# A change to a kernel

A Trainium2 kernel in raw Bass. Each change is traced through the code before it is run; then its result is given, and at the end why.

## The inputs

From the reference program:

~~~python
D_MODEL = 1024
BATCH = 1
SEQ = 256
DEPTH = 1
GRID_W = 64
CTX_LEN = 256
EPS = 1e-6
N_MOD = 6
SGU_WIDTH = 1024
SGU_CHUNK = 128
SGU_GROUPS = 8
SGU_GROUP_DIM = SGU_WIDTH // SGU_GROUPS
GLA_HEADS = 4
GLA_KEY_DIM = D_MODEL // 2
GLA_VAL_DIM = D_MODEL
GLA_HEAD_K = GLA_KEY_DIM // GLA_HEADS
GLA_HEAD_V = GLA_VAL_DIM // GLA_HEADS
GLA_RANK = 16
GLA_GATE_NORMALIZER = 16.0
GLA_CHUNK = 64
D_FF = 2816
CONV_K = 3
IN_SPLITS = (SGU_WIDTH, SGU_WIDTH, GLA_KEY_DIM, GLA_VAL_DIM, D_MODEL, D_MODEL, GLA_KEY_DIM, GLA_VAL_DIM, 2 * GLA_RANK)
D_IN = sum(IN_SPLITS)
OFF_KVG = sum(IN_SPLITS[:6])
DEPTH_2 = 2
N_MIXERS = 2
N_META = 16
GDN_HEADS = 8
GDN_HEAD_DIM = 128
GDN_WIDTH = GDN_HEADS * GDN_HEAD_DIM
GDN_CONV = 4
CHUNK = 64
META_PAD = (-N_META) % CHUNK
SC_WIDTH = D_MODEL
SC_CONV = 3
FFN_CONV = 3
N_LAYERS_A = (DEPTH_2 + 1) // 2
N_LAYERS_B = DEPTH_2 // 2
ALPHA = (2.0 * DEPTH_2) ** 0.25
BETA_INIT = (8.0 * DEPTH_2) ** -0.25
LN_EPS = 1e-5
RMS_EPS = 1e-6
L2_EPS = 1e-6
def setup_inputs(seed=0):
    out = dict(first_inputs(seed))
    for name, value in second_inputs(seed + 1).items():
        if name != "x":
            out[name + "_2"] = value
    return out
def setup_inputs(seed=0):
    import zlib
    import numpy as np
    out = dict(_drawn_inputs(seed))
    spreads = {}
    factors = {'c_ctx': 3.712,
     'b_ada': 4.296,
     'sgu_ln_g': 7.745,
     'sgu_ln_b': 64.0,
     'sgu_b': 3.903,
     'gla_b2': 8.0,
     'gla_norm_g': 4.202,
     'ffn_conv_b': 8.0,
     'a_norm_2': 22.965}
    for name, (base, spread) in spreads.items():
        noise = np.random.default_rng([zlib.crc32(name.encode()), seed]).standard_normal(out[name].shape)
        drawn = base * np.exp(spread * noise) if base else spread * noise
        out[name] = __import__('jax').numpy.asarray(drawn.astype(out[name].dtype))
    for name, factor in factors.items():
        out[name] = (out[name] * factor).astype(out[name].dtype)
    return out
~~~

## The kernel

This version passes the check below. Parts that the changes do not touch are left out, as marked.

~~~python
from contextlib import ExitStack
import numpy as np
import concourse.bass as bass
from concourse import mybir
F32 = mybir.dt.float32
F32R = mybir.dt.float32r
I32 = mybir.dt.int32
ALU = mybir.AluOpType
ACT = mybir.ActivationFunctionType
ds = bass.ds
P = 128
D = 1024
KD = D // P
N1 = 256
META = 16
N2 = META + N1
FF = 2816
KF = FF // P
HG, DK, DV = 4, 128, 256
RANK = 16
GC = 64
GRID = 64
HN = 8
# ... lines 24 to 26 left out
CHUNKS = [(0, 128), (128, 128), (256, 16)]
# ... lines 28 to 54 left out
def bass_two_blocks(nc, a, out):
    ctx = ExitStack()
    with ctx:
        base = nc.sbuf_base + (-nc.sbuf_base) % 64
        where = [base]
        def at(name, shape, offset, dt=F32):
            return nc.alloc_sbuf_tensor_at(name, shape, dt, offset=offset)
# ... lines 62 to 74 left out
        ident = sb("ident", [P, P])
        averages = sb("averages", [P, 4, P])
        over_d, over_dv, over_dh, ones = (averages[:, i] for i in range(4))
# ... lines 78 to 100 left out
        sq = sb("sq", [P, KD, N2])
        arena = where[0]
# ... lines 103 to 163 left out
        qkv = at("qkv", [P, 24, N2], arena)
        ksq = at("ksq", [P, HN, N2], arena + 26112)
        qg = at("qg", [P, HN, N2], arena + 34816)
        sz = at("sz", [P, HN, N2], arena + 43520)
        osq2 = at("osq2", [P, HN, N2], arena)
        convc = at("convc", [P, 4, N2], arena + 43520)
        on = at("on", [P, HN, N2], arena + 52224)
        conva = at("conva", [P, 4, N2], arena + 52224)
        s2 = at("s2", [P, HN, P], arena + 60928)
        sel = at("sel", [HN, HN, P], arena + 65024)
        tok = at("tok", [HN, 10, N2], arena + 69120)
# ... lines 175 to 180 stand in the diff
        pick = at("pick", [P, HN, HN], arena + 82240)
        cb = []
        for c, (_, cn) in enumerate(CHUNKS):
            B = {}
            if c < 2:
# ... lines 186 to 203 left out
        banks = [ctx.enter_context(nc.psum_tensor(f"bank{i}", [P, 512], F32)) for i in range(8)]
# ... lines 205 to 207 left out
        hi_ready, lo_ready, unit_used, banks_free = sems("hi_ready lo_ready unit_used banks_free")
# ... lines 209 to 231 left out
        conv4_seq, conv4_done, conv4_act = sems("conv4_seq conv4_done conv4_act")
        ba_done, tok_act, gcum_ready, tok_ready, tokx_done, toks_ready = sems(
            "ba_done tok_act gcum_ready tok_ready tokx_done toks_ready")
        qsq_ready, qss_done, qstd_ready, bc_done, bc_used = sems("qsq_ready qss_done qstd_ready bc_done bc_used")
# ... lines 236 to 241 left out
        onorm_sq, onorm_done, onorm_ms, onorm_std, onorm_r, ob2_done, on_used, sz_ready = sems(
            "onorm_sq onorm_done onorm_ms onorm_std onorm_r ob2_done on_used sz_ready")
        out_ready, stored = sems("out_ready stored")
        RMS_CTX, RMS_X, RMS_F, RMS_END, LN0 = 0, 1, 2, 3, 4
        S_X, S_GU, S_O, S_MERGED, S_F, S_H, S_ON, S_LN0, S_LN1, S_U, S_LN2 = range(11)
        whole = (a_hi, a_lo)
        half0 = (a_hi[:, :, 0:N1], a_lo[:, :, 0:N1])
# ... lines 249 to 254 stand in the diff
        G_ROWS, K_TOK, K_K, K_Q, V_TOK = range(5)
        def stage_banks(c, stage):
            b = 4 + 2 * ((5 * c + stage) % 2)
            return (b, b + 1)
        INV = [(0, (1, 2)), (3, (4, 5)), (6, (7,))]
# ... lines 260 to 270 left out
        def _(sp):
# ... lines 272 to 278 left out
            small(ident[:], a["ident"], first_in)
# ... lines 280 to 380 left out
        def _(pool):
# ... lines 382 to 384 left out
            pool.sem_inc(banks_free, SLOTS)
# ... lines 386 to 404 left out
            pool.wait_ge(pre_used, K_K + 1)
            pool.tensor_tensor(uu, mt, levels[:, 0].unsqueeze(1).broadcast_to([P, HN, P]), ALU.mult).then_inc(uu_pool, 1)
            pool.wait_ge(uu_pool, 1)
            pool.tensor_tensor(uu, ident[:].unsqueeze(1).broadcast_to([P, HN, P]), uu, ALU.subtract).then_inc(uu_pool, 1)
# ... lines 409 to 419 left out
        def _(pe):
            mm = nc.tensor.matmul
            def three(dst, pairs):
                n = 0
                last = 3 * len(pairs) - 1
# ... lines 425 to 441 left out
            def lin(name, n, ops, split=None, to=None, its=None, tiles=None):
                u0, t0 = UNIT0[name], TILE0[name]
                if to:
                    gather_first(to)
                def tile(it, s):
                    pe.wait_ge(lo_ready, it * 4 + (u0 + s + 1))
                    pe.wait_ge(banks_free, it * 4 + (t0 + s + 1))
                    m = 0
                    for k in range(KD):
                        if s == 0 and split is not None:
                            pe.wait_ge(split_ready, 8 * split + k + 1)
                        for w_, x_ in ((w_hi, ops[0]), (w_hi, ops[1]), (w_lo, ops[0])):
                            ins = mm(banks[s][:, 0:n], w_[:, s, k], x_[:, k, 0:n], start=(m == 0), stop=(m == 3 * KD - 1))
                            m += 1
                    ins.then_inc(unit_used, 1)
                    if to and s >= 2:
                        for i in ((0, 1), (2,))[s - 2]:
                            gather(to, it * 4 + i)
                if tiles:
                    for t in range(*tiles):
                        tile(t // SLOTS, t % SLOTS)
                    return
                with pe.Fori(*(its or (0, TILES_OF[name] // 4))) as it:
                    for s in range(SLOTS):
                        tile(it, s)
            def lin_tokens(name, tiles, pair=None):
                u0, t0 = UNIT0[name], TILE0[name]
                def two(it, s):
                    pe.wait_ge(lo_ready, it * 4 + (u0 + s + 2))
                    pe.wait_ge(banks_free, it * 4 + (t0 + s + 2))
                    for t in range(tiles):
                        dst = banks[s + t * 2 // tiles][:, 256 * (t % (tiles // 2)):][:, 0:256] \
                            .rearrange("p (u m) -> p u m", u=2)
                        tk = slice(t * P, t * P + P)
# ... lines 476 to 488 left out
            def down(i, n, to):
# ... lines 490 to 492 left out
                with pe.Fori(0, 2) as it:
                    for j in range(4):
                        pe.wait_ge(banks_free, it * 4 + (t0 + j + 1))
# ... lines 496 to 561 left out
            def scores(d):
# ... lines 563 to 569 left out
                for blk in range(2):
                    e, l = GC * d, GC * (1 - d)
                    tk = slice(blk * P, (blk + 1) * P)
# ... lines 573 to 590 left out
            def states(d):
                pe.wait_ge(kt_ready, 4 * d + 4)
                pe.wait_ge(banks_free, out_of("w_v"))
# ... lines 594 to 603 left out
            def outputs():
# ... lines 605 to 607 left out
                for blk in range(2):
                    for hh in range(HG):
                        for half in range(2):
                            c0, col = ((hh % 2) * 2 + half) * P, hh * DV + half * P
# ... lines 612 to 649 left out
            for b in range(2):
                pe.wait_ge(osq_ready, b + 1)
                for hh in (2 * b, 2 * b + 1):
                    for half in range(2):
                        ins = mm(banks[4 + b][:, (hh % 2) * N1:(hh % 2 + 1) * N1], over_dv, osq[:, hh, half],
# ... lines 655 to 665 left out
            lin("a_in", N2, whole, S_H, its=(0, 6))
            pe.wait_ge(gdn_in, 96)
            for j in range(2):
                for k in range(KD):
                    ins = mm(banks[6 + j][0:HN, 0:N2], wba[:, k, j * HN:(j + 1) * HN], h[:, k],
                             start=(k == 0), stop=(k == KD - 1))
                ins.then_inc(ba_done, 1)
            def head_rows(bank, src, n0, n1, done):
                for hh in range(HN):
                    ins = mm(banks[bank][0:HN, n0:n1], pick[:, hh], src[:, hh, n0:n1], start=(hh == 0), stop=(hh == HN - 1))
# ... lines 676 to 703 stand in the diff
                            pe.wait_ge(vb_ready, last_c + 1)
                        else:
                            pe.wait_ge(pre_used, 4 * last_c + last + 1)
                    for heads, dst in octet(stage_banks(c, stage), P if stage in (K_TOK, V_TOK) else cn, cn):
                        for i in range(4):
                            hh = heads.start + i
                            if stage == G_ROWS:
                                ins = mm(dst[:, i], sel[:, hh, 0:cn], tok[:, 1, tk], start=True, stop=True)
                            elif stage in (K_TOK, V_TOK):
                                ins = nc.tensor.transpose(dst[:, i], qkv[:, (8 if stage == K_TOK else 16) + hh, tk], ident[:])
                            else:
# ... lines 715 to 725 stand in the diff
                    for i in range(heads.stop - heads.start):
                        ins = nc.tensor.transpose(dst[:, i], cb[c][src][0:cn, heads.start + i], ident[0:cn, 0:cn])
                ins.then_inc(dst_sem, 1)
            def wait_flip(n):
                pe.wait_ge(u_ready_act, n + 1)
# ... lines 731 to 737 left out
            for lv in range(1, LOG2P):
                now = [c for c in range(3) if (lv, c) in STEP]
                before = {c: STEP[lv - 1, c] if lv > 1 else None for c in now}
                for c in now:
                    cn, B, i = CHUNKS[c][1], cb[c], STEP[lv, c]
# ... lines 743 to 747 left out
                    for heads, dst in octet((INV[c][0],), cn // 2, cn):
                        for hh in range(HN):
                            ins = mm(dst[:, hh].rearrange("p (n b) -> p n b", b=2 ** lv), B[f"ml{lv % 2}"][0:cn, hh],
                                     firsts(B["tt"][0:cn], lv)[:, hh], start=True, stop=True)
                    ins.then_inc(y_done, 1)
                for c in now:
                    cn, B, i = CHUNKS[c][1], cb[c], STEP[lv, c]
# ... lines 755 to 757 left out
                    for heads, dst in octet((INV[c][0],), cn // 2, cn):
                        for hh in range(HN):
                            ins = mm(dst[:, hh], B["uu"][0:cn, hh], B["yy"][0:cn, hh], start=True, stop=True)
# ... lines 761 to 765 left out
            def w_t(c):
                cn, B = CHUNKS[c][1], cb[c]
                if c == 2:
                    pe.wait_ge(wt_ready, 1)
                for heads, dst in octet((4, 5), cn, P):
                    for i in range(4):
                        hh = heads.start + i
                        ins = mm(dst[:, i], B["kbeg"][0:cn, hh], B["uu"][0:cn, hh], start=True, stop=True)
                ins.then_inc(wt_done, 1)
            for c, (c0, cn) in enumerate(CHUNKS):
                B, tk = cb[c], slice(c0, c0 + cn)
# ... lines 777 to 782 stand in the diff
                        hh = heads.start + i
                        ins = mm(dst[:, i], B["uu"][0:cn, hh], B["vb"][0:cn, hh], start=True, stop=(c == 0))
                        if c:
                            ins = mm(dst[:, i], B["tt"][:, hh], s2[:, hh], start=False, stop=True)
                ins.then_inc(vn_done, 1)
                if c < 2:
# ... lines 789 to 795 stand in the diff
                    pe.wait_ge(ov_taken, c)
                if c < 2:
                    for heads, dst in octet((6, 7), P, P):
                        for i in range(4):
                            hh = heads.start + i
                            ins = mm(dst[:, i], B["kdc"][0:cn, hh], vnew[0:cn, hh], start=True, stop=True)
                for heads, dst in octet((2, 3), cn, P):
                    for i in range(4):
                        hh = heads.start + i
                        ins = mm(dst[:, i], vnew[0:cn, hh], B["qkd"][0:cn, hh], start=True, stop=(c == 0))
                        if c:
                            ins = mm(dst[:, i], s2[:, hh], qg[:, hh, tk], start=False, stop=True)
                ins.then_inc(ov_done, 1)
            pe.wait_ge(onorm_sq, 3)
            head_rows(5, osq2, N1, N2, onorm_done)
            pe.wait_ge(onorm_r, 1)
            for i in range(4):
                if i >= 2:
                    pe.wait_ge(on_used, i - 1)
                for j in range(2):
                    ins = mm(banks[6 + i % 2][:, j * N1:(j + 1) * N1], sel[:, 2 * i + j], tok[:, 5, 0:N1], start=True, stop=True)
# ... lines 817 to 825 stand in the diff
            down(1, N2, mean("down1"))
            ln_norm(LN0 + 1)
            lin("b_cx", N2, whole, S_LN1)
            lin("b_b", N2, whole)
            lin("b_out", N2, (u_hi, u_lo), S_U, mean("b_out"))
            ln_norm(LN0 + 2)
            lin("up2", N2, whole, S_LN2)
# ... lines 833 to 835 left out
        def _(act):
            act_n = [0]
            def link(ins):
                act_n[0] += 1
                ins.then_inc(act_seq, 1)
                act.wait_ge(act_seq, act_n[0])
            def fn(out_, in_, f, **kw):
                return nc.scalar.activation(out_, in_, f, **kw)
            def round_unit(u, s):
                act.wait_ge(landed[s], u * 4 + 16 - 4 * s)
                fn(w_hi[:, s], w_raw[:, s], ACT.Copy).then_inc(hi_ready, 1)
            def lin(name, evac, its=None, after=None):
                u0 = UNIT0[name]
                with act.Fori(*(its or (0, TILES_OF[name] // 4))) as it:
                    for s in range(SLOTS):
                        act.wait_ge(unit_used, it * 4 + (u0 + s + 1))
                        if evac is not None:
                            evac(it * 4 + s, s)
                        round_unit(it * 4 + (u0 + s + 4), s)
                        if after is not None:
                            after(it * 4 + s)
# ... lines 857 to 885 left out
            def square_after(name):
                def after(t):
                    act.wait_ge(banks_free, t + (TILE0[name] + 5))
                    fn(sq[:, ds(t, 1), 0:N1], x[:, ds(t, 1)], ACT.Square).then_inc(sq_ready, 1)
                return after
            def root(i, n, e):
                act.wait_ge(ms_ready, i + 1)
                c0, bank = (N1, 4) if i == RMS_CTX else (0, 5)
                fn(rstd[:, c0:c0 + n], banks[bank][:, 0:n], ACT.Sqrt, bias=eps6[:, e:e + 1]).then_inc(std_ready, 1)
# ... lines 895 to 899 left out
            for k in range(KD):
                fn(sq[:, k, 0:N1], ctxt[:, k], ACT.Square).then_inc(sq_ready, 1)
# ... lines 902 to 906 left out
            def mod_rows(j):
# ... lines 908 to 910 left out
                fn(modrow[:, j % 2], banks[6 + j % 2][0:2, :], ACT.Copy).then_inc(modrow_ready, 1)
# ... lines 912 to 932 left out
            fn(wlr_hi[:], wlr[:], ACT.Copy).then_inc(wlr_ready, 1)
            lin("w_k", lambda t, s: fn(k1[:, ds(t, 1)], banks[s][:, :].unsqueeze(1), ACT.Copy).then_inc(banks_free, 1))
            def units(name, evac, a_, b_):
                u0 = UNIT0[name]
                for u in range(a_, b_):
                    act.wait_ge(unit_used, u0 + u + 1)
                    evac(u, u % SLOTS)
                    round_unit(u0 + u + 4, u % SLOTS)
            act.wait_ge(lr_done, 1)
            fn(lrs[:], banks[6][0:96, :], ACT.Copy).then_inc(lr_hi, 1)
            act.wait_ge(w2_in, 96)
            fn(w2s[:], w2[:], ACT.Copy).then_inc(w2_ready, 1)
            act.wait_ge(c_in, 16)
            fn(csil[:], csil[:], ACT.Silu).then_inc(csil_ready, 1)
            lin("w_q", lambda t, s: fn(q1[:, ds(t, 1)], banks[s][:, 0:N1].unsqueeze(1), ACT.Copy, scale=DK ** -0.5)
                .then_inc(banks_free, 1))
# ... lines 949 to 952 left out
            def evac_v(t, s):
                if s % 2 == 0:
                    return
                for b, dst in ((s - 1, vx), (s, vc)):
                    fn(dst[:, :, (t - 1) * P:(t + 1) * P], banks[b][:, :].rearrange("p (t m) -> p t m", t=2), ACT.Copy) \
                        .then_inc(banks_free, 1)
            def evac_vs(t, s):
                if s % 2 == 0:
                    return
                for b in range(2):
                    fn(vs[:, b, (t - 1) * P:(t + 1) * P], banks[s - 1 + b][:, 0:2 * P], ACT.Gelu).then_inc(banks_free, 1)
            def evac_u(t, s):
                fn(gu[:, t], banks[s][:, 0:N1], ACT.Gelu).then_inc(banks_free, 1)
            def evac_r(t, s):
                fn(sr[:, t], banks[s][:, 0:N1], ACT.Silu).then_inc(banks_free, 1)
            def powers(d):
# ... lines 969 to 971 left out
                last = flat[:, :, :, GC - 1] if d == 0 else flat[:, :, :, 0]
                fn(dec[:, d], last, ACT.Exp, scale=1 / 16).then_inc(exps_ready, 1)
# ... lines 974 to 976 left out
            def keys(d, blks):
                for blk in blks:
# ... lines 979 to 981 left out
                    fn(spare_hi[:, 2 * blk:2 * blk + 2], banks[4 + blk % 2][:, :].rearrange("p (h k) -> p h k", h=2),
                       ACT.Copy).then_inc(kt_ready, 1)
# ... lines 984 to 1030 left out
            lin("w_ga", lambda t, s: fn(ga[:, ds(t, 1)], banks[s][:, 0:N1].unsqueeze(1), ACT.Sigmoid).then_inc(banks_free, 1))
            lin("w_gb", lambda t, s: fn(gb[:, ds(t, 1)], banks[s][:, 0:N1].unsqueeze(1), ACT.Sigmoid).then_inc(banks_free, 1))
            split(S_O, half0[0], o1[:].rearrange("p h v t -> p (h v) t"), ob_ready, 0)
            lin("w_br_a", None)
            def round_merged(t):
                act.wait_ge(merged, t + 1)
                fn(half1[0][:, ds(t, 1)], gb[:, ds(t, 1)], ACT.Copy).then_inc(split_hi, 1)
# ... lines 1038 to 1041 left out
            def ffn(i, n, f, w_center, bias):
# ... lines 1043 to 1048 left out
                def tiles(it, first):
                    for p in range(2):
# ... lines 1051 to 1059 left out
                        fn(cbuf[:, p, 0:n], banks[s][:, 0:n], ACT.Identity, **kw).then_inc(banks_free, 1)
# ... lines 1061 to 1064 left out
                        fn(vbuf[:, p, 0:n], banks[s + 1][:, 0:n], ACT.Copy).then_inc(banks_free, 1)
# ... lines 1066 to 1079 left out
            def qkv_tiles(it, first):
                for s in range(SLOTS):
                    act.wait_ge(unit_used, it * 4 + (u0 + s + 1))
                    if not first:
                        act.wait_ge(conv4_act, it * 4 + (s - 3))
                    fn(conva[:, s], banks[s][:, 0:N2], ACT.Copy)
                    fn(convc[:, s], banks[s][:, 0:N2], ACT.Copy, scale=pv[:, ds(it * 4 + (PV["a_conv"] + 3 * 24 + s), 1)]) \
                        .then_inc(banks_free, 1)
                    round_unit(it * 4 + (u0 + s + 4), s)
            def qkv_activate(it):
                for s in range(SLOTS):
                    act.wait_ge(conv4_done, it * 4 + (s + 1))
                    fn(qkv[:, ds(it * 4 + s, 1)], convc[:, s].unsqueeze(1), ACT.Silu).then_inc(conv4_act, 1)
# ... lines 1093 to 1097 left out
            fn(ksq[:], qkv[:, 8:16], ACT.Square).then_inc(qsq_ready, 1)
            qkv_activate(5)
            fn(sq[:], qkv[:, 0:8], ACT.Square).then_inc(qsq_ready, 1)
            act.wait_ge(gdn_in, 96)
            act.wait_ge(ba_done, 2)
            fn(tok[:, 0], banks[6][0:HN, 0:N2], ACT.Sigmoid).then_inc(tok_act, 1)
            fn(tok[:, 1], banks[7][0:HN, 0:N2], ACT.Identity, bias=hb[:, 1:2]).then_inc(tok_act, 1)
            fn(hb[:, 2:3], hb[:, 0:1], ACT.Exp).then_inc(tok_act, 1)
            act.wait_ge(tok_act, 2)
            link(fn(tok[:, 5], tok[:, 1], ACT.Abs))
            link(fn(tok[:, 5], tok[:, 5], ACT.Exp, scale=-1.0))
            fn(tok[:, 5], tok[:, 5], ACT.Ln, bias=1.0).then_inc(tok_act, 1)
            def evac_z(t, s):
                fn(sz[:, t - 24], banks[s][:, 0:N2], ACT.Copy).then_inc(banks_free, 1)
            def length(j):
                act.wait_ge(qss_done, j + 1)
                fn(tok[:, 7 - j], banks[4 + j][0:HN, 0:N2], ACT.Sqrt, bias=eps6[0:HN, 0:1]).then_inc(qstd_ready, 1)
            act.wait_ge(conv4_act, 24)
            length(0)
            units("a_in", evac_z, 24, 25)
            act.wait_ge(gcum_ready, 1)
# ... lines 1119 to 1132 stand in the diff
                act.wait_ge(pre_used, 4 * c + G_ROWS + 1)
                fn(cb[c]["dd"][0:cn], cb[c]["dd"][0:cn], ACT.Exp).then_inc(dcy_exp, 1)
            def values(c):
                cn = CHUNKS[c][1]
                act.wait_ge(pre_done, 5 * c + V_TOK + 1)
                for heads, src in octet(stage_banks(c, V_TOK), P, cn):
                    for i in range(4):
# ... lines 1140 to 1148 stand in the diff
                values(c)
            act.wait_ge(banks_free, out_of("a_in"))
            fn(sz[:], sz[:], ACT.Silu).then_inc(sz_ready, 1)
            def flipped(c, dst, n):
                cn = CHUNKS[c][1]
                act.wait_ge(ut_done, n + 1)
                heads, src = octet(INV[c][1], cn, cn)[0]
                fn(cb[c][dst][0:cn, heads], src, ACT.Copy).then_inc(u_ready_act, 1)
            for c in range(3):
                flipped(c, "tt", c)
            for lv in range(1, LOG2P):
                now = [c for c in range(3) if (lv, c) in STEP]
                for c in now:
                    cn = CHUNKS[c][1]
                    act.wait_ge(y_done, STEP[lv, c] + 1)
                    _, src = octet((INV[c][0],), cn // 2, cn)[0]
                    fn(cb[c]["yy"][0:cn], src, ACT.Copy).then_inc(y_ready, 1)
                for c in now:
                    flipped(c, "uu", 3 + STEP[lv, c])
            def norm_root(j, tk):
                act.wait_ge(onorm_ms, j + 1)
                fn(tok[:, 5, tk], tok[:, 5, tk], ACT.Sqrt, bias=eps6[0:HN, 0:1], scale=1 / P).then_inc(onorm_std, 1)
            nc.scalar.preload_act_table(ACT.Sqrt)
            for c, (c0, cn) in enumerate(CHUNKS):
                act.wait_ge(vn_done, c + 1)
                heads, src = octet((0, 1), P, cn)[0]
                fn(vnews[c][0:cn, heads], src, ACT.Copy).then_inc(vnew_act, 1)
# ... lines 1176 to 1188 left out
                fn(osq2[:, :, c0:c0 + cn], on[:, :, c0:c0 + cn], ACT.Square).then_inc(onorm_sq, 1)
            norm_root(1, slice(N1, N2))
            act.wait_ge(on_used, 5)
            for k in range(KD):
                fn(a_hi[:, k, 0:N2], on[:, k], ACT.Copy).then_inc(split_hi, 1)
            lin("a_out", None)
            def ln(i):
                for k in range(KD):
                    act.wait_ge(cent_ready, 8 * (i - LN0) + k + 1)
                    fn(sq[:, k], h[:, k], ACT.Square).then_inc(sq_ready, 1)
# ... lines 1199 to 1206 left out
            with act.Fori(0, 4) as it:
                for s in range(SLOTS):
                    act.wait_ge(unit_used, it * 4 + (u0 + s + 1))
                    act.wait_ge(p_used, it * 2 + (s // 2 + 1))
                    fn((abuf if s % 2 == 0 else vbuf)[:, s // 2], banks[s][:, 0:N2], ACT.Copy).then_inc(banks_free, 1)
                    round_unit(it * 4 + (u0 + s + 4), s)
            def round_u(t):
                act.wait_ge(banks_free, t + (TILE0["b_b"] + 5))
                fn(u_hi[:, ds(t, 1)], ucv[:, ds(t, 1)], ACT.Copy).then_inc(split_hi, 1)
# ... lines 1216 to 1224 left out
        def _(dve):
            v = nc.vector
            dve_n = [0]
            def link(ins):
                dve_n[0] += 1
                ins.then_inc(dve_seq, 1)
                dve.wait_ge(dve_seq, dve_n[0])
# ... lines 1232 to 1285 left out
            mid, last = slice(2 * RANK, 4 * RANK), slice(4 * RANK, 6 * RANK)
# ... lines 1287 to 1289 left out
            v.tensor_tensor(w2s[last], w2[last], w2s[last].bitcast(F32), ALU.subtract).then_inc(w2_split, 1)
# ... lines 1291 to 1316 left out
            def differences(d):
                flat = ebuf[:, d].rearrange("p h (c t) -> p (h c) t", t=GC)
                last = (flat[:, :, GC - 1:GC] if d == 0 else flat[:, :, 0:1]).broadcast_to([P, HG * 8, GC])
# ... lines 1320 to 1367 left out
            def layer_norm_stats():
                dve.wait_ge(banks_free, out_of("w_vs"))
# ... lines 1370 to 1378 left out
            dve.wait_ge(banks_free, out_of("w_v"))
# ... lines 1380 to 1403 left out
            dve.wait_ge(banks_free, out_of("w_u"))
# ... lines 1405 to 1420 left out
            dve.wait_ge(banks_free, out_of("w_r"))
# ... lines 1422 to 1436 left out
            def lin(name, take):
                u0 = UNIT0[name]
                with dve.Fori(0, TILES_OF[name] // 4) as it:
                    for s in range(SLOTS):
                        dve.wait_ge(unit_used, it * 4 + (u0 + s + 1))
                        take(it * 4 + s, s)
# ... lines 1443 to 1450 left out
            lin("w_br_a", lambda t, s: v.tensor_tensor(ga[:, ds(t, 1)], banks[s][:, 0:N1].unsqueeze(1), ga[:, ds(t, 1)],
                                                       ALU.mult).then_inc(banks_free, 1))
            def merge(t, s):
                v.tensor_tensor(gb[:, ds(t, 1)], banks[s][:, 0:N1].unsqueeze(1), gb[:, ds(t, 1)], ALU.mult) \
                    .then_inc(banks_free, 1)
                dve.wait_ge(banks_free, t + (TILE0["w_br_b"] + 5))
# ... lines 1457 to 1459 left out
            def residual(name, j, dst, gains):
                def take(t, s):
                    v.scalar_tensor_tensor(x[:, ds(t, 1)], banks[s][:, 0:N1].unsqueeze(1), mod[:, 0, ds(t + j * KD, 1)],
                                           x[:, ds(t, 1)], ALU.mult, ALU.add).then_inc(banks_free, 1)
                    dve.wait_ge(banks_free, t + (TILE0[name] + 5))
# ... lines 1465 to 1470 left out
            def ffn(i, n, taps):
                t0, j0, nt = TILE0[f"up{i}"], KF * i, len(taps)
                c0 = conv_links[0]
                conv_links[0] += KF * (nt - 1)
                with dve.Fori(0, KF // 2) as it:
                    for m, (w, to, frm) in enumerate(taps):
                        for p in range(2):
                            if m == 0:
                                dve.wait_ge(banks_free, it * 4 + (t0 + 2 * p + 5))
                            else:
                                dve.wait_ge(conv_seq, it * (2 * (nt - 1)) + (c0 + 2 * (m - 1) + p + 1))
# ... lines 1482 to 1513 left out
            t0 = TILE0["a_in"]
            with dve.Fori(0, 6) as it:
                for m in range(3):
                    for s in range(SLOTS):
                        if m == 0:
                            dve.wait_ge(banks_free, it * 4 + (t0 + s + 5))
                        else:
                            dve.wait_ge(conv4_seq, it * 8 + (4 * (m - 1) + s + 1))
                        dst = convc[:, s, 3 - m:N2]
                        v.scalar_tensor_tensor(dst, conva[:, s, 0:N2 - 3 + m],
# ... lines 1524 to 1529 stand in the diff
            dve.wait_ge(tok_act, 4)
            link(v.scalar_tensor_tensor(tok[:, 5], tok[:, 1], 0.0, tok[:, 5], ALU.max, ALU.add))
            link(v.tensor_scalar(tok[:, 5], tok[:, 5], hb[:, 2:3], -1.0, ALU.mult, ALU.mult))
            link(v.tensor_tensor_scan(tok[:, 1], tokm[:], tok[:, 5], 0.0, ALU.mult, ALU.add))
            for ci, (c0, cn) in enumerate(CHUNKS):
                ins = v.tensor_copy(glast[:, ci:ci + 1], tok[:, 1, c0 + cn - 1:c0 + cn])
            link(ins)
            for ci, (c0, cn) in enumerate(CHUNKS):
                ins = v.tensor_scalar(tok[:, 3, c0:c0 + cn], tok[:, 1, c0:c0 + cn], glast[:, ci:ci + 1], -1.0,
                                      ALU.subtract, ALU.mult)
            ins.then_inc(gcum_ready, 1)
            dve.wait_ge(tok_act, 7)
            dve.wait_ge(qstd_ready, 1)
# ... lines 1543 to 1554 stand in the diff
                dd = B["dd"][0:cn]
                def staged(stage, width):
                    dve.wait_ge(pre_done, 5 * c + stage + 1)
                    return octet(stage_banks(c, stage), width, cn)
                def each_head(stage):
                    return [(h0.start + i, src[:, i]) for h0, src in staged(stage, cn) for i in range(4)]
                def per_token(j, hh):
                    return toks[0:cn, c, j, hh:hh + 1]
                def per_tokens(j, heads, n_):
                    return toks[0:cn, c, j, heads].unsqueeze(2).broadcast_to([cn, heads.stop - heads.start, n_])
                for hh, src in each_head(G_ROWS):
# ... lines 1566 to 1581 stand in the diff
                dve.wait_ge(pre_used, 4 * c + K_K + 1)
                v.tensor_tensor(uu, mt, levels[0:cn, 0, 0:cn].unsqueeze(1).broadcast_to([cn, HN, cn]), ALU.mult) \
                    .then_inc(uu_dve, 1)
                dve.wait_ge(uu_dve, 2 * c - 1)
                v.tensor_tensor(uu, ident[0:cn, 0:cn].unsqueeze(1).broadcast_to([cn, HN, cn]), uu, ALU.subtract) \
                    .then_inc(uu_dve, 1)
            dve.wait_ge(qstd_ready, 2)
            link(v.reciprocal(tok[:, 6], tok[:, 6]))
            link(v.tensor_scalar(tok[:, 6], tok[:, 6], 128 ** -0.5, None, ALU.mult))
            link(v.tensor_tensor(tok[:, 9], tok[:, 6], tok[:, 6], ALU.mult))
            def flipped(c, dst, n_):
                if c == 2:
                    return
                cn = CHUNKS[c][1]
# ... lines 1596 to 1600 left out
            for lv in range(1, LOG2P):
                now = [c for c in range(3) if (lv, c) in STEP]
                for c in now:
                    cn = CHUNKS[c][1]
# ... lines 1605 to 1611 left out
            def gated_outputs(chunks, tk):
                dve.wait_ge(onorm_sq, chunks)
                dve.wait_ge(sz_ready, 1)
                link(v.scalar_tensor_tensor(on[:, :, tk], on[:, :, tk], col("a_norm", 0), sz[:, :, tk], ALU.mult, ALU.mult))
            for c, (_, cn) in enumerate(CHUNKS):
# ... lines 1617 to 1625 left out
                else:
                    decay = glb[:, :, c:c + 1].broadcast_to([P, HN, P])
                    link(v.tensor_tensor(s2[:], s2[:], decay, ALU.mult))
                    for heads, src in octet((6, 7), P, P):
                        ins = v.tensor_tensor(s2[:, heads], s2[:, heads], src, ALU.add)
                ins.then_inc(s2_ready, 1)
# ... lines 1632 to 1642 stand in the diff
            for i in range(4):
                dve.wait_ge(ob2_done, i + 1)
                two = on[:, 2 * i:2 * i + 2, 0:N1]
                v.tensor_tensor(two, two, banks[6 + i % 2][:, :].rearrange("p (h t) -> p h t", h=2), ALU.mult) \
                    .then_inc(on_used, 1)
            dve.wait_ge(ob2_done, 5)
# ... lines 1649 to 1652 left out
            def add_to_h(t, s):
                v.scalar_tensor_tensor(h[:, ds(t, 1)], h[:, ds(t, 1)], ALPHA, banks[s][:, 0:N2].unsqueeze(1), ALU.mult,
                                       ALU.add).then_inc(banks_free, 1)
# ... lines 1656 to 1679 left out
            with dve.Fori(0, 4) as it:
                for p in range(2):
                    dve.wait_ge(banks_free, it * 4 + (t0 + 2 * p + 6))
# ... lines 1683 to 1697 left out
            def gate(t, s):
                v.tensor_tensor(ucv[:, ds(t, 1)], banks[s][:, 0:N2].unsqueeze(1), ucv[:, ds(t, 1)], ALU.mult) \
                    .then_inc(banks_free, 1)
# ... lines 1701 to 1717 left out
def _layout(i):
# ... lines 1719 to 1722 left out
    tiles = {"w_u": 8, "w_vs": 8, "w_q": 4, "w_r": 8, "w_ga": 8, "w_gb": 8, "w_k": 4, "w_v": 8}
# ... lines 1724 to 1728 left out
    a_in = f(i["a_w_in_2"])[0]
# ... lines 1730 to 1787 left out
~~~

## The check

Each version is built for the chip and then run in the instruction-level simulator with its race detector on. The run must end, and the outputs must be finite and agree with the reference within bounds. A version can fail by a data race, a semaphore race, a deadlock, NaN or inf, wrong values, a read of memory that it has not written, or a refusal by the build. The simulator fills memory that was never written with NaN and refuses most reads of bytes that still belong to an earlier tile.

## Change 1, to the kernel above

~~~diff
--- before.py
+++ after.py
@@ -175,6 +175,8 @@
         tokm = at("tokm", [HN, N2], arena + 80000)
         toks = at("toks", [P, 3, 5, HN], arena + 81088)
         glast = at("glast", [HN, 4], arena + 81568)
+        glsp = at("glsp", [HN, HN, 4], arena + 82496)
+        tok5sp = at("tok5sp", [HN, HN, N2 - N1], arena + 82624)
         glb = at("glb", [P, HN, 3], arena + 81600)
         hb = at("hb", [HN, 4], arena + 81696)
         wba = at("wba", [P, KD, 2 * HN], arena + 81728)
@@ -249,6 +251,7 @@
         half1 = (a_hi[:, :, N1:], a_lo[:, :, N1:])
         def out_of(name):
             return TILE0[name] + TILES_OF[name] + 4
+        CHUNK_ENDS = [(c0, c0 + cn) for c0, cn in CHUNKS]
         STEPS = [(lv, c) for lv in range(1, LOG2P) for c, (_, cn) in enumerate(CHUNKS) if 2 ** lv < cn]
         STEP = {step: i for i, step in enumerate(STEPS)}
         FLIPS = list(range(len(CHUNKS))) + [c for _, c in STEPS]
@@ -676,28 +679,27 @@
                 ins.then_inc(done, 1)
             pe.wait_ge(qsq_ready, 1)
             head_rows(4, ksq, 0, N2, qss_done)
-            lin("a_in", N2, whole, tiles=(24, 28))
+            lin("a_in", N2, whole, tiles=(24, 27))
+            pe.wait_ge(qsq_ready, 2)
+            head_rows(5, sq, 0, N2, qss_done)
+            lin("a_in", N2, whole, tiles=(27, 29))
             pe.wait_ge(tok_ready, 1)
             for ci, (c0, cn) in enumerate(CHUNKS):
                 for j, r in enumerate((7, 1, 2, 3, 8)):
                     ins = nc.tensor.transpose(banks[6][0:cn, (5 * ci + j) * HN:(5 * ci + j + 1) * HN],
                                               tok[:, r, c0:c0 + cn], ident[0:HN, 0:HN])
             ins.then_inc(tokx_done, 1)
-            for hh in range(HN):
-                ins = mm(banks[7][:, 3 * hh:3 * hh + 3], sel[:, hh], glast[:, 0:3], start=True, stop=True)
-            ins.then_inc(tokx_done, 1)
-            pe.wait_ge(qsq_ready, 2)
-            head_rows(5, sq, 0, N2, qss_done)
-            for hh in range(HN):
-                if hh < 4:
-                    pe.wait_ge(*((qstd_ready, 1), (qstd_ready, 2), (toks_ready, 1), (toks_ready, 2))[hh])
-                else:
-                    pe.wait_ge(bc_used, hh - 3)
-                mm(banks[4 + hh % 4][:, 0:N2], sel[:, hh], tok[:, 2], start=True, stop=True).then_inc(bc_done, 1)
-            pe.wait_ge(bc_used, HN)
+            mm(banks[7][:, 0:4 * HN], ones[0:HN], glsp[:].rearrange("p h c -> p (h c)"), start=True, stop=True) \
+                .then_inc(tokx_done, 1)
+            pe.wait_ge(qstd_ready, 2)
             for c, (c0, cn) in enumerate(CHUNKS):
                 tk = slice(c0, c0 + cn)
                 for stage in range(5):
+                    if c == 0 and stage in (G_ROWS, K_K, K_Q):
+                        t = 29 + (G_ROWS, K_K, K_Q).index(stage)
+                        lin("a_in", N2, whole, tiles=(t, t + 1))
+                    if c == 0 and stage == K_TOK:
+                        pe.wait_ge(toks_ready, 2)
                     if 5 * c + stage >= 2:
                         last_c, last = divmod(5 * c + stage - 2, 5)
                         if last == V_TOK:
@@ -715,11 +717,16 @@
                                 ins = mm(dst[:, i], qkv[:, 8 + hh, tk], qkv[:, (8 if stage == K_K else 0) + hh, tk],
                                          start=True, stop=True)
                     ins.then_inc(pre_done, 1)
-                    if c == 0 and stage < 4:
-                        lin("a_in", N2, whole, tiles=(28 + stage, 29 + stage))
+                    if c == 1 and stage < 4:
+                        for hh in (2 * stage, 2 * stage + 1):
+                            if hh == 0:
+                                pe.wait_ge(banks_free, out_of("a_in"))
+                            elif hh >= 4:
+                                pe.wait_ge(bc_used, hh - 3)
+                            mm(banks[hh % 4][:, 0:N2], sel[:, hh], tok[:, 2], start=True, stop=True).then_inc(bc_done, 1)
             pe.wait_ge(pre_used, 12)
             pe.wait_ge(vb_ready, 3)
-            pe.wait_ge(banks_free, out_of("a_in"))
+            pe.wait_ge(bc_used, HN)
             def flip(c, src, dst_sem):
                 cn = CHUNKS[c][1]
                 for heads, dst in octet(INV[c][1], cn, cn):
@@ -777,6 +784,9 @@
                 vnew = vnews[c]
                 if c:
                     pe.wait_ge(wt_ready, c)
+                    if c == 2:
+                        pe.wait_ge(onorm_sq, 1)
+                        head_rows(4, osq2, *CHUNK_ENDS[0], onorm_done)
                     pe.wait_ge(s2_ready, c)
                 for heads, dst in octet((0, 1), P, cn):
                     for i in range(4):
@@ -789,7 +799,7 @@
                     w_t(c + 1)
                 if c == 2:
                     pe.wait_ge(onorm_sq, 2)
-                    head_rows(4, osq2, 0, N1, onorm_done)
+                    head_rows(4, osq2, *CHUNK_ENDS[1], onorm_done)
                 pe.wait_ge(vnew_act, c + 1)
                 pe.wait_ge(vnew_dve, c + 1)
                 if c:
@@ -817,9 +827,8 @@
                 ins.then_inc(ob2_done, 1)
             pe.wait_ge(onorm_r, 2)
             pe.wait_ge(ov_taken, 3)
-            for hh in range(HN):
-                ins = mm(banks[3][:, 16 * hh:16 * hh + 16], sel[:, hh], tok[:, 5, N1:N2], start=True, stop=True)
-            ins.then_inc(ob2_done, 1)
+            mm(banks[3][:, 0:HN * (N2 - N1)], ones[0:HN], tok5sp[:].rearrange("p h t -> p (h t)"), start=True, stop=True) \
+                .then_inc(ob2_done, 1)
             lin("a_out", N2, whole, S_ON, mean("a_out"))
             ln_norm(LN0)
             lin("up1", N2, whole, S_LN0)
@@ -1119,14 +1128,15 @@
             fn(tok[:, 2], tok[:, 1], ACT.Exp).then_inc(tok_act, 1)
             fn(tok[:, 3], tok[:, 3], ACT.Exp).then_inc(tok_act, 1)
             fn(glast[:, 0:3], glast[:, 0:3], ACT.Exp).then_inc(tok_act, 1)
-            units("a_in", evac_z, 25, 28)
+            units("a_in", evac_z, 25, 27)
+            length(1)
+            units("a_in", evac_z, 27, 29)
             act.wait_ge(tokx_done, 2)
             for ci, (c0, cn) in enumerate(CHUNKS):
                 ins = fn(toks[0:cn, ci], banks[6][0:cn, ci * 5 * HN:(ci + 1) * 5 * HN]
                          .rearrange("p (j h) -> p j h", j=5), ACT.Copy)
             ins.then_inc(toks_ready, 1)
-            fn(glb[:], banks[7][:, 0:3 * HN].rearrange("p (h c) -> p h c", h=HN), ACT.Copy).then_inc(toks_ready, 1)
-            length(1)
+            fn(glb[:], banks[7][:, 0:4 * HN].rearrange("p (h c) -> p h c", h=HN)[:, :, 0:3], ACT.Copy).then_inc(toks_ready, 1)
             nc.scalar.preload_act_table(ACT.Exp)
             def decays(c):
                 cn = CHUNKS[c][1]
@@ -1140,9 +1150,9 @@
                         hh = heads.start + i
                         ins = fn(cb[c]["vb"][0:cn, hh], src[:, i], ACT.Identity, scale=toks[0:cn, c, 0, hh:hh + 1])
                 ins.then_inc(vb_ready, 1)
-            units("a_in", evac_z, 28, 29)
+            units("a_in", evac_z, 29, 30)
             decays(0)
-            units("a_in", evac_z, 29, 32)
+            units("a_in", evac_z, 30, 32)
             for c in range(3):
                 if c:
                     decays(c)
@@ -1524,6 +1534,7 @@
                                                pv[:, ds(it * 4 + (PV["a_conv"] + 24 * m + s), 1)], dst, ALU.mult, ALU.add) \
                             .then_inc(conv4_done if m == 2 else conv4_seq, 1)
             link(v.memset(tokm[:], 1.0))
+            v.memset(glast[:, 3:4], 0.0)
             for c0, _ in CHUNKS:
                 ins = v.memset(tokm[:, c0:c0 + 1], 0.0)
             link(ins)
@@ -1543,12 +1554,14 @@
             link(v.reciprocal(tok[:, 8], tok[:, 7]))
             link(v.tensor_tensor(tok[:, 8], tok[:, 8], tok[:, 8], ALU.mult))
             link(v.tensor_tensor(tok[:, 8], tok[:, 8], tok[:, 0], ALU.mult))
+            v.tensor_tensor(glsp[:], glast[:].unsqueeze(1).broadcast_to([HN, HN, 4]),
+                            ident[0:HN, 0:HN].unsqueeze(2).broadcast_to([HN, HN, 4]), ALU.mult)
             v.tensor_tensor(tok[:, 3], tok[:, 3], tok[:, 8], ALU.mult).then_inc(tok_ready, 1)
-            for hh in range(HN):
-                dve.wait_ge(bc_done, hh + 1)
-                if hh == 0:
-                    dve.wait_ge(conv4_act, 24)
-                v.tensor_tensor(qg[:, hh], qkv[:, hh], banks[4 + hh % 4][:, 0:N2], ALU.mult).then_inc(bc_used, 1)
+            dve.wait_ge(conv4_act, 24)
+            def gated_queries(h0):
+                for hh in (h0, h0 + 1):
+                    dve.wait_ge(bc_done, hh + 1)
+                    v.tensor_tensor(qg[:, hh], qkv[:, hh], banks[hh % 4][:, 0:N2], ALU.mult).then_inc(bc_used, 1)
             dve.wait_ge(toks_ready, 2)
             for c, (_, cn) in enumerate(CHUNKS):
                 B = cb[c]
@@ -1566,16 +1579,22 @@
                     ins = v.scalar_tensor_tensor(dd[:, hh], src, per_token(1, hh), levels[0:cn, LOG2P, 0:cn],
                                                  ALU.subtract, ALU.add)
                 ins.then_inc(pre_used, 1)
+                if c == 1:
+                    gated_queries(0)
                 for heads, src in staged(K_TOK, P):
                     if c < 2:
                         v.tensor_tensor(B["kdc"][0:cn, heads], src, per_tokens(3, heads, P), ALU.mult)
                     ins = v.tensor_tensor(B["kbeg"][0:cn, heads], src, per_tokens(2, heads, P), ALU.mult)
                 ins.then_inc(pre_used, 1)
+                if c == 1:
+                    gated_queries(2)
                 dve.wait_ge(dcy_exp, c + 1)
                 for stage, dst in ((K_K, "mt"), (K_Q, "qkd")):
                     for hh, src in each_head(stage):
                         ins = v.scalar_tensor_tensor(B[dst][0:cn, hh], src, per_token(4, hh), dd[:, hh], ALU.mult, ALU.mult)
                     ins.then_inc(pre_used, 1)
+                    if c == 1:
+                        gated_queries(4 if stage == K_K else 6)
             for c in (1, 2):
                 cn = CHUNKS[c][1]
                 uu, mt = cb[c]["uu"][0:cn], cb[c]["mt"][0:cn]
@@ -1632,11 +1651,16 @@
                 if c == 1:
                     gated_outputs(2, slice(0, N1))
             def factor(j, tk):
-                dve.wait_ge(onorm_done, j + 1)
+                dve.wait_ge(onorm_done, j + 2)
                 v.tensor_tensor(tok[:, 5, tk], banks[4 + j][0:HN, tk], tok[:, 9, tk], ALU.mult).then_inc(onorm_ms, 1)
                 dve.wait_ge(onorm_std, j + 1)
                 link(v.reciprocal(tok[:, 5, tk], tok[:, 5, tk]))
-                v.tensor_tensor(tok[:, 5, tk], tok[:, 5, tk], tok[:, 6, tk], ALU.mult).then_inc(onorm_r, 1)
+                last = v.tensor_tensor(tok[:, 5, tk], tok[:, 5, tk], tok[:, 6, tk], ALU.mult)
+                if j:
+                    link(last)
+                    last = v.tensor_tensor(tok5sp[:], tok[:, 5, tk].unsqueeze(1).broadcast_to([HN, HN, N2 - N1]),
+                                           ident[0:HN, 0:HN].unsqueeze(2).broadcast_to([HN, HN, N2 - N1]), ALU.mult)
+                last.then_inc(onorm_r, 1)
             factor(0, slice(0, N1))
             factor(1, slice(N1, N2))
             gated_outputs(3, slice(N1, N2))
~~~

### Trace

1. Hunks in order.
- New `glsp` [8,8,4] at arena+82496 and `tok5sp` [8,8,16] at arena+82624.
- `CHUNK_ENDS` = (0,128), (128,256), (256,272).
- PE: `a_in` tiles 24-26, then `head_rows(5, sq)`, tiles 27-28, then the transposes into bank 6. One `ones` matmul of `glsp` goes into bank 7. The broadcast loop is removed. `qstd_ready` 2 is awaited. Tiles 29-31 move within chunk 0, ahead of stages 0, 2 and 3, and `toks_ready` 2 is awaited before K_TOK.
- PE: the broadcasts move to chunk 1, banks `hh % 4`. `bc_used` 8 is awaited before the flips.
- PE: `head_rows(4, osq2)` is split into two halves, so `onorm_done` gains one increment.
- PE: one `ones` matmul of `tok5sp` into bank 3.
- ACT: the `units` ranges shift, `length(1)` moves earlier, `glb` reads 4-wide groups.
- DVE: `glast[:, 3:4]` memset, the `glsp` product, `gated_queries`, `onorm_done` j+2, the `tok5sp` product.

2. Space and layout. `pick` is 8·8·4 = 256 bytes from 82240 and ends at 82496. `glsp` is 128 bytes and ends at 82624. `tok5sp` is 512 bytes and ends at 83136. Where `cb[c]` and the other arena tiles lie is in left-out lines, so overlap with them cannot be tested.

3. `glsp`. Does every input have an ordered writer? Column 3 of `glast` is written by the new memset. The memsets of `tokm` follow it and end in `link(ins)`, a completion wait on the DVE queue, and many more links come before the read. Columns 0:3 come from the DVE copies and then the ACT in-place Exp, the seventh `tok_act` increment (0,1,hb,5 give 4; 2,3,glast give 7). `dve.wait_ge(tok_act, 7)` stands before the product. PE reads `glsp` after `tok_ready` 1, which is attached to the next DVE instruction; the Trainium skill page PSUM — Partial Sum Buffer calls the VectorE queue strict FIFO. The same page family warns that same-engine order is no visibility fence, but that is about a next instruction of the same engine; here the reader is PE, which waits for `tok_ready`. The value is out[p,(h,c)] = Σ_k ones[k,p]·glast[k,c]·δ(k,h) = glast[h,c]. `glb` takes `[:, :, 0:3]` of 4-wide groups, which matches. Both inputs start at partition 0.

4. Bank 5 and `qss_done`. PE increments: bank 4 gives 1, bank 5 gives 2. ACT order: ksq square, `qkv_activate(5)`, sq square (`qsq_ready` 2), ..., `length(0)`, unit 24, wait `gcum_ready`, three Exps, units 25-26, `length(1)`, units 27-28, wait `tokx_done` 2. PE tile 27 now also stands behind `qsq_ready` 2, which ACT gives before `length(0)`. Tile 28 needs `banks_free` from the evacuation of 24 and `lo_ready` after `round_unit` at unit 24. `tok_ready` needs `tok_act` 7 and `qstd_ready` 1, both before unit 25. No cycle forms: PE reaches the transposes after tile 28.

5. Banks 4-7 at chunk 0. `stage_banks(0,0)` = (4,5), stage 1 = (6,7). Stage 0 overwrites banks 4 and 5, which `length(0)` and `length(1)` read; `pe.wait_ge(qstd_ready, 2)` closes both. Stage 1 overwrites banks 6 and 7, read by the `toks` and `glb` copies; `pe.wait_ge(toks_ready, 2)` closes it. ACT reads banks 6/7 only after `tokx_done` 2. The earlier readers of 6/7 (`tok_act` 1, 2) precede `tok_ready`. Stage 0 reads `tok[:, 1]`, covered by `tok_ready`.

6. Tiles 29-31. Tile 29 needs the evacuation of 25, tile 30 of 26, tile 31 of 27, all before ACT's `tokx_done` wait. ACT: unit 29, `decays(0)` (`pre_used` 1, after PE stage 0, which follows tile 29), units 30-31, `values(0)`. PE stage 2: tile 30, then `pre_used` 1. Stage 3: tile 31, then `pre_used` 2 (DVE K_TOK, needing only `pre_done` 2). Stage 4: `pre_used` 3 needs `dcy_exp` 1. The `round_unit` calls at 29-31 wait on `landed` for `a_out` weights; their issue is in left-out lines and depends on the same unit order as before. The chain closes.

7. Broadcasts in chunk 1. After stage 0, hh 0 waits `out_of("a_in")`, all z evacuations, which ACT finishes before `values(0)`. Banks 0-3 are free. hh 4 waits `bc_used` 1, hh 5 waits 2, hh 6 waits 3, hh 7 waits 4: each bank's previous reader. DVE: G_ROWS(1), queries 0-1 (`bc_done` 1, 2 follow `pre_done` 6), K_TOK, queries 2-3, K_K, 4-5, K_Q, 6-7. PE stage 2 of chunk 1 waits `pre_used` 5, then hh 4 needs `bc_used` 1, which DVE gives right after. Stage 4 waits `pre_used` 7, given before queries 4-5. No cycle. `bc_used` 8, awaited before the flips, guards banks 0-3.

8. The later `qg` write. `qg` sits at arena+34816, distinct from `ksq` and `sz`. It is read by PE in the `c ≥ 1` output matmuls, after `bc_used` 8. Whether a `cb` buffer aliases it is in lines 186-203, left out. `tok[:, 2]` is not rewritten in the printed lines before chunk 1.

9. The split `head_rows`. `osq2` at the arena start aliases `qkv`; its writers are unchanged. In c = 2 the first half reads `osq2[:, :, 0:128]` after `onorm_sq` 1, which is chunk 0's square if increments go one per chunk. It writes bank 4. Who last read bank 4? `w_t(2)` at c = 1 wrote `octet((4,5), 16, P)`, and its evacuation raises `wt_ready`. `w_t(1)` gives `wt_ready` 1 and `w_t(2)` gives 2. The new call stands after `pe.wait_ge(wt_ready, c)` with c = 2, so both evacuations are complete. If the evacuation's increment sits on its last read, the bank is free.

10. Second half. `start=(hh == 0)` clears the written bits of bank 4 on quadrant 0, while the data in columns 0:128 stays, as the PSUM page states for `first_mm`. The first group ended before, since matmuls complete in order. Columns 128:256 are overwritten and then accumulated. Between the halves PE writes banks 0 and 1 only, and `w_t` is skipped for c = 2.

11. `onorm_done` counts: halves give 1 and 2, `head_rows(5, ...)` gives 3. `factor(0)` waits 2, `factor(1)` waits 3, which matches. `onorm_sq` 1 depends on chunk 0's outputs, which PE issued long before, so no deadlock arises there.

12. `tok5sp`. `link(last)` orders the product after the `tok[:, 5, 256:272]` write. `onorm_r` 2 rides on the product itself, and PE waits for it and `ov_taken` 3. The output is 128 columns, (h t) layout, equal to the old 16·hh slices. `ones[0:HN]` is [8,128] and the moving operand [8,128].

13. Removed waits: `qstd_ready` 1/2 and `toks_ready` 1/2 are replaced (step 5), `bc_used` 8 is moved (step 7), and the old `out_of("a_in")` wait is moved to hh 0. `conv4_act` 24 is kept on DVE. DVE later overwrites `tok[:, 6]` after `qstd_ready` 2, unchanged.

14. Weighing. No printed line gives a race, cycle or wrong count. The riskiest new access is the early bank 4 write, closed by `pe.wait_ge(wt_ready, c)`. Next comes possible aliasing of the new tiles with unseen buffers. A pass is expected.

Verdict before the run: it passes the check (chance of passing: 77 in 100).

### Result

The version passed the check.

## Why change 1 passed

A near version read memory that it had not written, or went out of bounds:

~~~text
RuntimeError: Attempt to read data for sbuf tensor glast_150 (id: 107) accessed memory that's potentially conflicting with
  - adaw21_94 (line 61, 
~~~

From that version to this one:

~~~diff
--- before.py
+++ after.py
@@ -1535,4 +1535,5 @@
                             .then_inc(conv4_done if m == 2 else conv4_seq, 1)
             link(v.memset(tokm[:], 1.0))
+            v.memset(glast[:, 3:4], 0.0)
             for c0, _ in CHUNKS:
                 ins = v.memset(tokm[:, c0:c0 + 1], 0.0)
~~~

The most fragile spot is the padding column of `glast`. The tile is `[HN, 4]`, and `CHUNKS` has three entries. The DVE `tensor_copy` writes `glast[:, ci:ci + 1]` for ci = 0, 1, 2, and ACT exponentiates `glast[:, 0:3]`. The new `glsp` product reads `glast[:]`, all four columns. In the printed code only `v.memset(glast[:, 3:4], 0.0)` writes column 3, and the `link(ins)` after the `tokm` memsets completes before the read.

The near version lacks that memset. Its message names `glast_150` and a conflict with `adaw21_94`, likely an earlier arena tile over the same bytes; that allocation is not printed. The rule comes from the simulator, as the message shows: most reads of bytes still owned by an earlier tile are refused, even when the value is discarded.

The old code avoided it because the removed matmuls read only `glast[:, 0:3]`.

The value is indeed discarded. Stale column 3 reaches only output columns 4·hh+3 of bank 7, and `glb` takes `[:, :, 0:3]`. On a chip the near version would likely give the same numbers (not run).

The trace in hindsight. Step 3 decided it: it asked who writes each input of `glsp` and found the memset for column 3. Steps 2, 6, 8 and 9 rested on left-out lines: arena overlap, the `landed` issue order, `qg` aliasing, and the `wt_ready` increments. The pass settles these in the simulator. Step 14 ranked the early bank 4 write as riskiest, while the near version's fault lay in step 3's padding column.

To carry over. When a change widens a read from a slice to a whole padded tile in reused arena space (`glast[:, 0:3]` to `glast[:]`), check that the padding has a writer under that name before the read, even if the padded result is thrown away.
